# A change to a kernel

A Trainium2 kernel in Tile. Each change is traced through the code before it is run; then its result is given, and at the end why.

## The inputs

From the reference program:

~~~python
D_MODEL = 1024
BATCH = 1
SEQ = 1024
DEPTH = 1
CONV_WIDTH = D_MODEL
CONV_K = 3
HEAD_DIM = 64
N_Q_HEADS = 8
N_KV_HEADS = 2
GQA_GROUP = N_Q_HEADS // N_KV_HEADS
WINDOW = 128
BLOCK = WINDOW
ROPE_THETA = 10000.0
Q_WIDTH = N_Q_HEADS * HEAD_DIM
KV_WIDTH = N_KV_HEADS * HEAD_DIM
D_FF = 2816
FFN_CONV_K = 3
EPS = 1e-5
IN_SIZES = (CONV_WIDTH, CONV_WIDTH, CONV_WIDTH, Q_WIDTH, KV_WIDTH, KV_WIDTH, D_MODEL, D_MODEL)
IN_WIDTH = sum(IN_SIZES)
IN_SPLITS = tuple(int(c) for c in np.cumsum(IN_SIZES)[:-1])
kernel_name = "hybrid_shortconv_swa_sinks_convffn"
_drawn_inputs = setup_inputs
def setup_inputs(seed: int = 0) -> dict:
    key = jax.random.key(seed)
    ks = jax.random.split(key, 20)
    f32 = jnp.float32
    def nrm(k, shape, scale):
        return jax.random.normal(k, shape, f32) * scale
    x = jax.random.normal(ks[0], (BATCH, SEQ, D_MODEL), f32)
    positions = jnp.broadcast_to(jnp.arange(SEQ, dtype=jnp.int32), (BATCH, SEQ))
    return {
        "x": x,
        "positions": positions,
        "norm_mix_w": 1.0 + nrm(ks[1], (DEPTH, D_MODEL), 0.02),
        "w_in": nrm(ks[2], (DEPTH, D_MODEL, IN_WIDTH), D_MODEL ** -0.5),
        "b_in": nrm(ks[3], (DEPTH, IN_WIDTH), 0.02),
        "conv_mix_w": nrm(ks[4], (DEPTH, CONV_K, CONV_WIDTH), CONV_K ** -0.5),
        "w_conv_out": nrm(ks[5], (DEPTH, CONV_WIDTH, D_MODEL), CONV_WIDTH ** -0.5),
        "w_attn_out": nrm(ks[6], (DEPTH, Q_WIDTH, D_MODEL), Q_WIDTH ** -0.5),
        "b_attn_out": nrm(ks[7], (DEPTH, D_MODEL), 0.02),
        "sinks": nrm(ks[8], (DEPTH, N_Q_HEADS), 1.0),
        "w_mix_out": nrm(ks[9], (DEPTH, D_MODEL, D_MODEL), D_MODEL ** -0.5),
        "norm_ffn_w": 1.0 + nrm(ks[10], (DEPTH, D_MODEL), 0.02),
        "w_ffn_up": nrm(ks[11], (DEPTH, D_MODEL, 2 * D_FF), D_MODEL ** -0.5),
        "ffn_conv_w": nrm(ks[12], (DEPTH, FFN_CONV_K, D_FF), FFN_CONV_K ** -0.5),
        "ffn_conv_b": nrm(ks[13], (DEPTH, D_FF), 0.02),
        "w_ffn_down": nrm(ks[14], (DEPTH, D_FF, D_MODEL), D_FF ** -0.5),
        "norm_final_w": 1.0 + nrm(ks[15], (D_MODEL,), 0.02),
    }
def setup_inputs(seed=0):
    import zlib
    import numpy as np
    out = dict(_drawn_inputs(seed))
    spreads = {}
    factors = {'norm_mix_w': 2.783,
     'b_attn_out': 44.096,
     'sinks': 64.0,
     'norm_ffn_w': 12.652,
     'ffn_conv_b': 17.574,
     'norm_final_w': 8.172,
     'b_in': 3.464}
    for name, (base, spread) in spreads.items():
        noise = np.random.default_rng([zlib.crc32(name.encode()), seed]).standard_normal(out[name].shape)
        drawn = base * np.exp(spread * noise) if base else spread * noise
        out[name] = __import__('jax').numpy.asarray(drawn.astype(out[name].dtype))
    for name, factor in factors.items():
        out[name] = (out[name] * factor).astype(out[name].dtype)
    return out
~~~

## The kernel

This version passes the check below. Lines that stand in the diff are not repeated here, as marked.

~~~python
from contextlib import ExitStack
import numpy as np
import concourse.bass as bass
import concourse.tile as tile
from concourse import mybir
from concourse._compat import with_exitstack
F32 = mybir.dt.float32
F32R = mybir.dt.float32r
I32 = mybir.dt.int32
AF = mybir.ActivationFunctionType
ALU = mybir.AluOpType
P = 128
D = 1024
T = 1024
KC = D // P
NT = T // P
DFF = 2816
NF = DFF // P
NG = NF // 2
# ... lines 20 to 25 stand in the diff
NEG = -3.0e38
COL_BIN = 0
COL_CW = COL_BIN + 46
COL_BAO = COL_CW + 24
COL_FW = COL_BAO + 8
COL_FB = COL_FW + 3 * NF
# ... lines 32 to 41 stand in the diff
def pieces_of_inv_two_pi(n):
    from fractions import Fraction
    rest = 1 / (2 * Fraction(314159265358979323846264338327950288419716939937510, 10 ** 50))
    out = []
    for _ in range(n):
        e = 0
        while rest * Fraction(2) ** e < 2 ** 11:
            e += 1
        k = int(rest * Fraction(2) ** e)
        out.append(float(Fraction(k) / Fraction(2) ** e))
        rest -= Fraction(k) / Fraction(2) ** e
    return out
@with_exitstack
def hybrid_kernel(ctx, tc, x, pos, cst, pcol, norms, w_in, w_ao, w_co, w_mix, w_up, w_down, out):
# ... lines 56 to 170 stand in the diff
            o = b ^ 1
            nc.gpsimd.dma_start(sw[b * 32:(b + 1) * 32], r[o * 32:(o + 1) * 32])
# ... lines 173 to 225 stand in the diff
            sink = pc(COL_SINK + 4 * g + c)
            nc.vector.tensor_tensor_reduce(
                out=p[:, c], in0=s[:, c], in1=masks[0 if n == 0 else 1], scale=SCALE, scalar=sink,
                op0=ALU.add, op1=ALU.max, accum_out=st[:, 0, c:c + 1])
        nc.vector.tensor_scalar_mul(st[:, 1], st[:, 0], -1.0)
# ... lines 231 to 324 stand in the diff
        nc.scalar.activation(gs, gemm_feat(unit(w_in[U_GC + j], f"gc{j}"), u, f"gc{j}"), AF.Sigmoid, bias=pc(COL_BIN + U_GC + j))
        return gs
    def merge(j, gs):
        nc.vector.tensor_mul(gs, gs, ycs[j])
        nc.vector.tensor_add(gs, gs, ms[j])
# ... lines 330 to 372 stand in the diff
        nc.vector.scalar_tensor_tensor(t[:, 1:], pa[:, :-1], pc(COL_FW + NF + i), t[:, 1:], op0=ALU.mult, op1=ALU.add)
# ... lines 374 to 399 stand in the diff
    return np.ascontiguousarray(v.transpose(2, 1, 0, 3)).reshape(len(starts), P, KC * P)
def _units_of_row_pairs(w):
    n = w.shape[0] // (2 * P)
    v = w.reshape(n, 2, P, 2, 512)
    return np.ascontiguousarray(v.transpose(0, 3, 2, 1, 4)).reshape(n, 2, P, 1024)
def _layout(x, positions, norm_mix_w, w_in, b_in, conv_mix_w, w_conv_out, w_attn_out, b_attn_out, sinks,
            w_mix_out, norm_ffn_w, w_ffn_up, ffn_conv_w, ffn_conv_b, w_ffn_down, norm_final_w):
    a = np.arange
    q0, k0 = 3 * D, 3 * D + 512
    starts = [np.concatenate([q0 + c * HD + a(HD), q0 + (4 + c) * HD + a(HD)]) for c in range(4)]
    starts += [k0 + a(P), k0 + P + a(P)]
    for base in (D, 2 * D, 0, k0 + 2 * P, k0 + 2 * P + D):
        starts += [base + j * P + a(P) for j in range(8)]
    win = _units_of_columns(w_in[0], starts)
    rows = np.concatenate([np.concatenate([c * HD + a(HD), (4 + c) * HD + a(HD)]) for c in range(4)])
    wao = w_attn_out[0][rows].reshape(4, P, 4, 2, P).transpose(2, 1, 3, 0, 4)
    ups = []
    for i in range(NF):
        ups += [i * P + a(P), DFF + i * P + a(P)]
    cols = [
        b_in[0][np.stack(starts, 1)],
        conv_mix_w[0].reshape(3 * 8, P).T,
        b_attn_out[0].reshape(8, P).T,
        ffn_conv_w[0].reshape(3 * NF, P).T,
        ffn_conv_b[0].reshape(NF, P).T,
        np.broadcast_to(sinks[0][None, :], (P, 8)),
    ]
    cst = np.zeros((P, N_CST), np.float32)
    cst[:, CST_ID:CST_ID + P] = np.eye(P, dtype=np.float32)
    q, k = a(P)[:, None], a(256)[None, :]
# ... lines 430 to 441 stand in the diff
        "w_in": win,
        "w_ao": wao.reshape(4, P, 1024),
        "w_co": _units_of_row_pairs(w_conv_out[0]),
        "w_mix": _units_of_row_pairs(w_mix_out[0]),
        "w_up": _units_of_columns(w_ffn_up[0], ups),
        "w_down": _units_of_row_pairs(w_ffn_down[0]),
    }
def kernel(**inputs):
    import concourse.bacc as _bacc
    from concourse.bass_utils import run_bass_kernel_spmd as _run
    laid = _layout(**{n: np.asarray(v) for n, v in inputs.items()})
    nc = _bacc.Bacc("TRN2", target_bir_lowering=False, num_devices=1)
    arrays, args = {}, []
    for name, v in laid.items():
        v = np.ascontiguousarray(v)
# ... lines 457 to 463 stand in the diff
~~~

## The check

Each version is built for the chip and then run in the instruction-level simulator with its race detector on. The run must end, and the outputs must be finite and agree with the reference within bounds. A version can fail by a data race, a semaphore race, a deadlock, NaN or inf, wrong values, a read of memory that it has not written, or a refusal by the build. The simulator fills memory that was never written with NaN and refuses most reads of bytes that still belong to an earlier tile. Tile gives a tile its slot at its first write; tiles of one tag take their slots in the order in which the code first writes them, while other ready work may be reordered; a deadlock over slots is found when the kernel is built.

## Change 1, to the kernel above

~~~diff
--- before.py
+++ after.py
@@ -20,6 +20,7 @@
 HD = 64
 WIN = 128
 EPS = 1e-5
+N_ACT = 18
 SCALE = HD ** -0.5
 MAGIC = 12582912.0
 TWO_PI = 6.283185307179586
@@ -32,10 +33,9 @@
 COL_SINK = COL_FB + NF
 N_COL = COL_SINK + 8
 CST_ID = 0
-CST_MASK = 128
-CST_FREQ = CST_MASK + 512
-CST_SIN = CST_FREQ + 1
-N_CST = CST_SIN + 1
+CST_FREQ = 128
+CST_MASK = CST_FREQ + 32
+N_CST = CST_MASK + 512
 U_Q, U_K, U_V = 0, 4, 5
 U_C, U_X, U_B = 6, 14, 22
 U_GC, U_GA = 30, 38
@@ -56,115 +56,208 @@
     nc = tc.nc
     const = ctx.enter_context(tc.tile_pool(name="const", bufs=1))
     big = ctx.enter_context(tc.tile_pool(name="big", bufs=1))
-    actp = ctx.enter_context(tc.tile_pool(name="actp", bufs=25))
+    midp = ctx.enter_context(tc.tile_pool(name="midp", bufs=2))
+    actp = ctx.enter_context(tc.tile_pool(name="actp", bufs=N_ACT))
     rawp = ctx.enter_context(tc.tile_pool(name="rawp", bufs=2))
     wp = ctx.enter_context(tc.tile_pool(name="wp", bufs=3))
-    small = ctx.enter_context(tc.tile_pool(name="small", bufs=4))
+    small = ctx.enter_context(tc.tile_pool(name="small", bufs=3))
     psum = ctx.enter_context(tc.tile_pool(name="psum", bufs=4, space=bass.MemoryType.PSUM))
     def act(name, dt=F32, shape=(P, T)):
         return actp.tile(list(shape), dt, name=name, tag="act")
+    def mid(name, dt=F32, shape=(P, 4, T)):
+        return midp.tile(list(shape), dt, name=name, tag="mid")
     def ps(name, shape=(P, T)):
         return psum.tile(list(shape), F32, name=name, tag="mm")
     cst_sb = const.tile([P, N_CST], F32, name="cst_sb")
     pcol_sb = const.tile([P, N_COL], F32, name="pcol_sb")
     ident = cst_sb[:, CST_ID:CST_ID + P]
     masks = [cst_sb[:, CST_MASK + 256 * i:CST_MASK + 256 * (i + 1)] for i in range(2)]
+    eps = const.tile([P, 1], F32, name="eps")
     def pc(i):
         return pcol_sb[:, i:i + 1]
     def norm_weights(i):
         wb = act(f"nw{i}")
         nc.scalar.dma_start(wb, norms[i:i + 1, :].broadcast_to([P, D]))
         return wb
-    def unit(src, name):
+    def load_unit(src, name):
         raw = rawp.tile([P, 1024], F32, name=f"raw_{name}", tag="raw")
         nc.sync.dma_start(raw, src)
-        hl = wp.tile([P, 2, 1024], F32R, name=f"w_{name}", tag="w")
-        nc.scalar.copy(hl[:, 0], raw)
-        nc.vector.tensor_sub(hl[:, 1], raw, hl[:, 0].bitcast(F32))
-        return hl
-    def split(src, hi, lo):
+        return raw
+    def split_unit(raw, name, spare=False, eng=None):
+        if spare:
+            hi, lo = act(f"wh_{name}", F32R), act(f"wl_{name}", F32R)
+        else:
+            hl = wp.tile([P, 2, 1024], F32R, name=f"w_{name}", tag="w")
+            hi, lo = hl[:, 0], hl[:, 1]
+        split(raw, hi, lo, eng)
+        return hi, lo
+    def unit(src, name, spare=False):
+        return split_unit(load_unit(src, name), name, spare)
+    def split(src, hi, lo, eng=None):
         nc.scalar.copy(hi, src)
-        nc.vector.tensor_sub(lo, src, hi.bitcast(F32))
+        (eng or nc.vector).tensor_sub(lo, src, hi.bitcast(F32))
     def mm3(dst, ah, al, bh, bl, first, last):
         nc.tensor.matmul(dst, ah, bh, start=first, stop=False)
         nc.tensor.matmul(dst, ah, bl, start=False, stop=False)
         nc.tensor.matmul(dst, al, bh, start=False, stop=last)
-    def rstd_of(xt, name):
-        junk = act(f"sq_{name}")
+    def rstd_of(sums, name):
         st = small.tile([P, 6], F32, name=f"st_{name}", tag="st")
-        nc.scalar.activation(junk, xt, AF.Square, accum_out=st[:, 0:1])
-        nc.vector.tensor_scalar(st[:, 1:2], st[:, 0:1], 1.0 / D, EPS, op0=ALU.mult, op1=ALU.add)
-        nc.scalar.activation(st[:, 2:3], st[:, 1:2], AF.Sqrt)
+        if len(sums) > 1:
+            nc.vector.tensor_add(st[:, 0:1], sums[0], sums[1])
+            sums = [st[:, 0:1]]
+        nc.scalar.activation(st[:, 2:3], sums[0], AF.Sqrt, bias=eps, scale=1.0 / D)
+        nc.vector.tensor_scalar(st[:, 1:2], sums[0], 1.0 / D, EPS, op0=ALU.mult, op1=ALU.add)
         nc.vector.reciprocal(st[:, 3:4], st[:, 2:3])
-        nc.vector.tensor_mul(st[:, 4:5], st[:, 3:4], st[:, 3:4])
-        nc.vector.tensor_mul(st[:, 4:5], st[:, 4:5], st[:, 1:2])
+        nc.vector.scalar_tensor_tensor(st[:, 4:5], st[:, 3:4], st[:, 1:2], st[:, 3:4], op0=ALU.mult, op1=ALU.mult)
         nc.vector.tensor_scalar(st[:, 4:5], st[:, 4:5], -0.5, 1.5, op0=ALU.mult, op1=ALU.add)
         nc.vector.tensor_mul(st[:, 5:6], st[:, 3:4], st[:, 4:5])
-        return st[:, 5:6], junk
-    def normed(xt, wb, u, t, name):
-        r, junk = rstd_of(xt, name)
-        nc.vector.scalar_tensor_tensor(junk, xt, r, wb, op0=ALU.mult, op1=ALU.mult)
+        return st[:, 5:6]
+    def square_sum(xt, junk, name):
+        ss = small.tile([P, 1], F32, name=f"ss_{name}", tag="ss", bufs=4)
+        nc.scalar.activation(junk, xt, AF.Square, accum_out=ss)
+        return ss
+    def norm_rows(xt, wb, name):
+        y = act(f"y_{name}")
+        r = rstd_of([square_sum(xt, y, name)], name)
+        nc.vector.scalar_tensor_tensor(y, xt, r, wb, op0=ALU.mult, op1=ALU.mult)
+        return y
+    def norm_cols(y, u, t, name):
         tp = ps(f"tp_{name}", (P, KC, P))
         for kc in range(KC):
-            nc.tensor.transpose(tp[:, kc], junk[:, kc * P:(kc + 1) * P], ident)
+            nc.tensor.transpose(tp[:, kc], y[:, kc * P:(kc + 1) * P], ident)
         cols = slice(t * P, (t + 1) * P)
         split(tp, u[:, 0, :, cols], u[:, 1, :, cols])
-    def gemm_feat(hl, u, name):
+    def gemm_part(acc, w, u, cols, kcs=range(KC)):
+        for kc in kcs:
+            f = slice(kc * P, (kc + 1) * P)
+            mm3(acc[:, cols], w[0][:, f], w[1][:, f], u[:, 0, kc, cols], u[:, 1, kc, cols], kc == 0, kc == KC - 1)
+    halves = [slice(h * 512, (h + 1) * 512) for h in range(2)]
+    def gemm_feat(w, u, name):
         acc = ps(f"ps_{name}")
-        for h in range(2):
-            cols = slice(h * 512, (h + 1) * 512)
-            for kc in range(KC):
-                f = slice(kc * P, (kc + 1) * P)
-                mm3(acc[:, cols], hl[:, 0, f], hl[:, 1, f], u[:, 0, kc, cols], u[:, 1, kc, cols], kc == 0, kc == KC - 1)
+        for cols in halves:
+            gemm_part(acc, w, u, cols)
         return acc
-    nc.scalar.dma_start(cst_sb, cst)
-    nc.scalar.dma_start(pcol_sb, pcol)
-    wb = norm_weights(0)
-    posi = act("posi", I32)
-    u = big.tile([P, 2, KC, T], F32R, name="u1", tag="u")
-    xts = []
-    for t in range(NT):
-        xt = act(f"x_{t}")
-        nc.sync.dma_start(xt, x[t * P:(t + 1) * P, :])
-        xts.append(xt)
-    for t in range(NT):
-        normed(xts[t], wb, u, t, f"a{t}")
-    nc.scalar.dma_start(posi, pos.broadcast_to([P, T]))
-    def rope_tables():
+    def rope_angles():
         v = nc.vector
         c = pieces_of_inv_two_pi(5)
-        ang, a1r, rr, f, acc = act("ang"), act("a1", F32R), act("rr"), act("f"), act("turn")
-        a1 = a1r.bitcast(F32)
-        v.tensor_copy(acc, posi)
-        v.tensor_scalar_mul(ang, acc, cst_sb[:, CST_FREQ:CST_FREQ + 1])
+        tmp = act("rt", F32, (P, 4, NT, 32))
+        ang, rr, f, acc = [tmp[:, i] for i in range(4)]
+        a1r, ri = act("rt_a1", F32R, (P, NT, 32)), act("rt_i", I32, (P, NT, 32))
+        a1, a2 = a1r.bitcast(F32), ang
+        v.tensor_copy(posf, posi)
+        v.tensor_mul(ang, posf.unsqueeze(2).broadcast_to([P, NT, 32]),
+                     cst_sb[:, CST_FREQ:CST_FREQ + 32].unsqueeze(1).broadcast_to([P, NT, 32]))
         v.tensor_copy(a1r, ang)
         v.tensor_sub(ang, ang, a1)
-        a2 = ang
         v.tensor_scalar_mul(f, a1, c[0])
-        ri = act("ri", I32)
         v.tensor_copy(ri, f)
         v.tensor_copy(rr, ri)
         v.tensor_sub(acc, f, rr)
-        for a, ci in ((a2, c[0]), (a1, c[1]), (a2, c[1]), (a1, c[2])):
+        yield
+        for i, (a, ci) in enumerate(((a2, c[0]), (a1, c[1]), (a2, c[1]), (a1, c[2]))):
             v.tensor_scalar(rr, a, ci, MAGIC, op0=ALU.mult, op1=ALU.add)
             v.tensor_scalar_sub(rr, rr, MAGIC)
             v.scalar_tensor_tensor(f, a, ci, rr, op0=ALU.mult, op1=ALU.subtract)
             v.tensor_add(acc, acc, f)
+            if i == 1:
+                yield
+        yield
         for a, ci in ((a2, c[2]), (a1, c[3]), (a2, c[3]), (a1, c[4])):
             v.scalar_tensor_tensor(acc, a, ci, acc, op0=ALU.mult, op1=ALU.add)
         v.tensor_scalar_add(f, acc, MAGIC)
         v.tensor_scalar_sub(f, f, MAGIC)
-        v.tensor_sub(acc, acc, f)
-        sin = act("sin")
-        nc.scalar.activation(sin, acc, AF.Sin, scale=cst_sb[:, CST_SIN:CST_SIN + 1])
+        v.tensor_sub(ang, acc, f)
         v.tensor_scalar_add(acc, acc, 0.25)
         v.tensor_scalar_add(f, acc, MAGIC)
         v.tensor_scalar_sub(f, f, MAGIC)
-        v.tensor_sub(acc, acc, f)
-        cos = act("cos")
-        nc.scalar.activation(cos, acc, AF.Sin, scale=TWO_PI)
-        return cos, sin
-    def rope(acc, col, name):
+        v.tensor_sub(rr, acc, f)
+        sint, cost = act("sint", F32, (P, NT, 2, 2, 32)), act("cost", F32, (P, NT, 2, 2, 32))
+        for i in range(2):
+            for dst, src, sign in ((cost, rr, 1), (sint, ang, 2 * i - 1)):
+                nc.scalar.activation(dst[:, :, :, i], src.unsqueeze(2).broadcast_to([P, NT, 2, 32]), AF.Sin, scale=sign * TWO_PI)
+        tables.extend([cost, sint])
+        yield
+    def rope_table(src, name):
+        tp = ps(f"tp_{name}", (P, NT, P))
+        for t in range(NT):
+            nc.tensor.transpose(tp[:, t], src[:, t].rearrange("p a b f -> p (a b f)"), ident)
+        dst = act(name)
+        nc.scalar.copy(dst, tp.rearrange("p t q -> p (t q)"))
+        return dst
+    posi = const.tile([P, NT], I32, name="posi")
+    posf = const.tile([P, NT], F32, name="posf")
+    u = big.tile([P, 2, KC, T], F32R, name="u1", tag="u")
+    tables = []
+    angles = rope_angles()
+    xts, ys, early, ps_early = {}, {}, {}, {}
+    def load_x(t):
+        xts[t] = act(f"x_{t}")
+        nc.sync.dma_start(xts[t], x[t * P:(t + 1) * P, :])
+    def rows_of(t):
+        ys[t] = norm_rows(xts[t], wb, f"a{t}")
+    def cols_of(t):
+        norm_cols(ys[t], u, t, f"a{t}")
+    def part(name, qt):
+        if qt == 0:
+            ps_early[name] = ps(f"ps_{name}")
+        gemm_part(ps_early[name], early[name], u, slice(qt * 256, (qt + 1) * 256))
+    with tc.manual_schedule():
+        nc.vector.memset(eps, EPS)
+        warm = small.tile([P, 1], F32, name="warm", tag="warm", bufs=1)
+        nc.scalar.activation(warm, eps, AF.Sqrt)
+        load_x(0)
+        nc.gpsimd.dma_start(posi, pos)
+        wb = act("nw0")
+        nc.sync.dma_start(wb, norms[0:1, :].broadcast_to([P, D]))
+        load_x(1)
+        nc.sync.dma_start(cst_sb[:, :CST_MASK], cst[:, :CST_MASK])
+        raw_k = load_unit(w_in[U_K], "k")
+        load_x(2)
+        load_x(3)
+        raw_q0 = load_unit(w_in[U_Q], "q0")
+        load_x(4)
+        rows_of(0)
+        rows_of(1)
+        cols_of(0)
+        early["k"] = split_unit(raw_k, "k", eng=nc.gpsimd)
+        cols_of(1)
+        raw_q1 = load_unit(w_in[U_Q + 1], "q1")
+        load_x(5)
+        load_x(6)
+        load_x(7)
+        nc.sync.dma_start(pcol_sb, pcol)
+        nc.sync.dma_start(cst_sb[:, CST_MASK:], cst[:, CST_MASK:])
+        rows_of(2)
+        early["q0"] = split_unit(raw_q0, "q0")
+        rows_of(3)
+        part("k", 0)
+        cols_of(2)
+        early["q1"] = split_unit(raw_q1, "q1")
+        rows_of(4)
+        part("q0", 0)
+        cols_of(3)
+        next(angles)
+        rows_of(5)
+        part("q1", 0)
+        part("k", 1)
+        cols_of(4)
+        rows_of(6)
+        part("q0", 1)
+        cols_of(5)
+        next(angles)
+        rows_of(7)
+        part("q1", 1)
+        part("k", 2)
+        cols_of(6)
+        part("q0", 2)
+        cols_of(7)
+        next(angles)
+        part("q1", 2)
+        next(angles)
+        for name in ("k", "q0", "q1"):
+            part(name, 3)
+        w_q2 = unit(w_in[U_Q + 2], "q2")
+    def rope(acc, col, name, hi, lo):
         r, sw, q = act(f"r_{name}"), act(f"sw_{name}"), act(f"q_{name}")
         nc.scalar.activation(r, acc, AF.Identity, bias=pc(col))
         for b in range(4):
@@ -173,53 +266,42 @@
         nc.vector.tensor_mul(q, r, cos)
         nc.vector.tensor_mul(sw, sw, sin)
         nc.vector.tensor_add(q, q, sw)
-        hi, lo = act(f"h_{name}", F32R), act(f"l_{name}", F32R)
         split(q, hi, lo)
-        return hi, lo
-    ps_q0 = gemm_feat(unit(w_in[U_Q], "q0"), u, "q0")
-    ps_q1 = gemm_feat(unit(w_in[U_Q + 1], "q1"), u, "q1")
-    cos, sin = rope_tables()
-    qs = [rope(ps_q0, COL_BIN + U_Q, "q0"), rope(ps_q1, COL_BIN + U_Q + 1, "q1")]
-    kk = rope(gemm_feat(unit(w_in[U_K], "k"), u, "k"), COL_BIN + U_K, "k")
+    kh, kl = act("kh", F32R), act("kl", F32R)
+    qh, ql = mid("qh", F32R), mid("ql", F32R)
+    ps_early["q2"] = gemm_feat(w_q2, u, "q2")
+    cos, sin = rope_table(tables[0], "cos"), rope_table(tables[1], "sin")
+    rope(ps_early["k"], COL_BIN + U_K, "k", kh, kl)
+    for i in range(4):
+        if i == 3:
+            ps_early["q3"] = gemm_feat(unit(w_in[U_Q + 3], "q3"), u, "q3")
+        rope(ps_early[f"q{i}"], COL_BIN + U_Q + i, f"q{i}", qh[:, i], ql[:, i])
     pv = gemm_feat(unit(w_in[U_V], "v"), u, "v")
     vraw = act("vraw")
     nc.scalar.activation(vraw, pv, AF.Identity, bias=pc(COL_BIN + U_V))
+    gas = [None] * 8
+    def half_gate(j, h, box={}):
+        if h == 0:
+            box["w"] = unit(w_in[U_GA + j], f"ga{j}")
+            box["acc"] = ps(f"ps_ga{j}")
+        gemm_part(box["acc"], box["w"], u, halves[h])
+        if h == 1:
+            gas[j] = act(f"ga{j}")
+            nc.scalar.activation(gas[j], box["acc"], AF.Identity, bias=pc(COL_BIN + U_GA + j))
+    half_gate(0, 0)
     tv = ps("tv", (P, NT, P))
     for t in range(NT):
         nc.tensor.transpose(tv[:, t], vraw[:, t * P:(t + 1) * P], ident)
     vh, vl = act("vh", F32R, (P, NT, P)), act("vl", F32R, (P, NT, P))
     split(tv, vh, vl)
-    for i in (2, 3):
-        qs.append(rope(gemm_feat(unit(w_in[U_Q + i], f"q{i}"), u, f"q{i}"), COL_BIN + U_Q + i, f"q{i}"))
-    def conv_c(i):
-        c = act(f"c{i}")
-        nc.scalar.activation(c, gemm_feat(unit(w_in[U_C + i], f"c{i}"), u, f"c{i}"), AF.Identity, bias=pc(COL_BIN + U_C + i))
-        return c
-    def conv_x(i, c):
-        px = gemm_feat(unit(w_in[U_X + i], f"x{i}"), u, f"x{i}")
-        nc.vector.scalar_tensor_tensor(c, px, pc(COL_BIN + U_X + i), c, op0=ALU.add, op1=ALU.mult)
-        t = act(f"cv{i}")
-        nc.vector.tensor_scalar_mul(t, c, pc(COL_CW + 2 * 8 + i))
-        nc.vector.scalar_tensor_tensor(t[:, 1:], c[:, :-1], pc(COL_CW + 8 + i), t[:, 1:], op0=ALU.mult, op1=ALU.add)
-        nc.vector.scalar_tensor_tensor(t[:, 2:], c[:, :-2], pc(COL_CW + i), t[:, 2:], op0=ALU.mult, op1=ALU.add)
-        return t
-    def conv_b(i, t):
-        pb = gemm_feat(unit(w_in[U_B + i], f"b{i}"), u, f"b{i}")
-        nc.vector.scalar_tensor_tensor(t, pb, pc(COL_BIN + U_B + i), t, op0=ALU.add, op1=ALU.mult)
-        hi, lo = act(f"zh{i}", F32R), act(f"zl{i}", F32R)
-        split(t, hi, lo)
-        return hi, lo
-    o_raw = [act(f"o{c}") for c in range(4)]
-    def attn_a(n, g):
+    last = {}
+    def attn_scores(n, g):
         rows = slice(g * HD, (g + 1) * HD)
         w0 = max(0, n - 1) * P
         s = ps(f"s{n}{g}", (P, 4, 256))
-        kh, kl = kk
+        qc, kc = slice(n * P, (n + 1) * P), slice(w0, w0 + 256)
         for c in range(4):
-            qh, ql = qs[c]
-            qc = slice(n * P, (n + 1) * P)
-            kc = slice(w0, w0 + 256)
-            mm3(s[:, c], qh[rows, qc], ql[rows, qc], kh[rows, kc], kl[rows, kc], True, True)
+            mm3(s[:, c], qh[rows, c, qc], ql[rows, c, qc], kh[rows, kc], kl[rows, kc], True, True)
         p = act(f"p{n}{g}", F32, (P, 4, 256))
         st = small.tile([P, 5, 4], F32, name=f"sm{n}{g}", tag="sm")
         for c in range(4):
@@ -231,94 +313,107 @@
         for c in range(4):
             nc.scalar.activation(p[:, c], p[:, c], AF.Exp, bias=st[:, 1, c:c + 1], accum_out=st[:, 2, c:c + 1])
         nc.vector.tensor_add(st[:, 3], st[:, 1], pcol_sb[:, COL_SINK + 4 * g:COL_SINK + 4 * g + 4])
-        nc.scalar.activation(st[:, 4], st[:, 3], AF.Exp)
+        last["exp"] = nc.scalar.activation(st[:, 4], st[:, 3], AF.Exp).ins
         nc.vector.tensor_add(st[:, 2], st[:, 2], st[:, 4])
         nc.vector.reciprocal(st[:, 3], st[:, 2])
         nc.vector.tensor_mul(p, p, st[:, 3].unsqueeze(2).broadcast_to([P, 4, 256]))
         return p
-    def attn_b(n, g, p):
-        rows = slice(g * HD, (g + 1) * HD)
-        n0 = max(0, n - 1)
+    def attn_keys(n, g, p):
         pt = ps(f"pt{n}{g}", (P, 2, 4, P))
         for k2 in range(2):
             for c in range(4):
                 nc.tensor.transpose(pt[:, k2, c], p[:, c, k2 * P:(k2 + 1) * P], ident)
         hi, lo = act(f"ph{n}{g}", F32R, (P, 2, 4, P)), act(f"pl{n}{g}", F32R, (P, 2, 4, P))
         split(pt, hi, lo)
+        return hi, lo
+    def attn_values(n, g, hi, lo):
+        rows = slice(g * HD, (g + 1) * HD)
+        n0 = max(0, n - 1)
         o = ps(f"o{n}{g}", (P, 4, P))
         for k2 in range(2):
             mm3(o, vh[:, n0 + k2], vl[:, n0 + k2], hi[:, k2], lo[:, k2], k2 == 0, k2 == 1)
-        for c in range(4):
-            eng = nc.scalar.copy if c % 2 else nc.vector.tensor_copy
-            eng(o_raw[c][rows, n * P:(n + 1) * P], o[rows, c])
+        qc = slice(n * P, (n + 1) * P)
+        split(o[rows], qh[rows, :, qc], ql[rows, :, qc])
     steps = [(n, g) for n in range(NT) for g in range(2)]
-    zs = {}
-    cs = conv_c(0)
-    pend = []
-    fill = {2: lambda: conv_x(0, cs), 5: lambda: conv_b(0, fres[2])}
-    fres = {}
+    p = attn_scores(*steps[0])
+    half_gate(0, 1)
     for i, (n, g) in enumerate(steps):
-        pend.append((n, g, attn_a(n, g)))
-        if i in fill:
-            fres[i] = fill[i]()
-        if i == 8:
-            cs1 = conv_c(1)
-        if i == 11:
-            fres[i] = conv_x(1, cs1)
-        if len(pend) > 1:
-            attn_b(*pend.pop(0))
-    zs[0] = fres[5]
-    attn_b(*pend.pop(0))
-    zs[1] = conv_b(1, fres[11])
-    ohl = []
-    for c in range(4):
-        hi, lo = act(f"oh{c}", F32R), act(f"ol{c}", F32R)
-        split(o_raw[c], hi, lo)
-        ohl.append((hi, lo))
-    ms = []
+        if i + 1 < len(steps):
+            p_next = attn_scores(*steps[i + 1])
+        hl = attn_keys(n, g, p)
+        if i < 14:
+            half_gate(1 + i // 2, i % 2)
+        if i == 14:
+            w_c0 = unit(w_in[U_C], "c0")
+            ps_c0 = ps("ps_c0")
+            gemm_part(ps_c0, w_c0, u, halves[0])
+        if i == 15:
+            gemm_part(ps_c0, w_c0, u, halves[1])
+        attn_values(n, g, *hl)
+        p = p_next
+    def conv_c(i, acc=None):
+        if acc is None:
+            acc = gemm_feat(unit(w_in[U_C + i], f"c{i}"), u, f"c{i}")
+        c = act(f"c{i}")
+        nc.scalar.activation(c, acc, AF.Identity, bias=pc(COL_BIN + U_C + i))
+        return c
+    def conv_x(i, c):
+        px = gemm_feat(unit(w_in[U_X + i], f"x{i}"), u, f"x{i}")
+        nc.vector.scalar_tensor_tensor(c, px, pc(COL_BIN + U_X + i), c, op0=ALU.add, op1=ALU.mult)
+        t = act(f"cv{i}")
+        nc.vector.tensor_scalar_mul(t, c, pc(COL_CW + 2 * 8 + i))
+        nc.vector.scalar_tensor_tensor(t[:, 1:], c[:, :-1], pc(COL_CW + 8 + i), t[:, 1:], op0=ALU.mult, op1=ALU.add)
+        nc.vector.scalar_tensor_tensor(t[:, 2:], c[:, :-2], pc(COL_CW + i), t[:, 2:], op0=ALU.mult, op1=ALU.add)
+        return t
+    def conv_b(i, t, z):
+        pb = gemm_feat(unit(w_in[U_B + i], f"b{i}"), u, f"b{i}")
+        nc.vector.scalar_tensor_tensor(t, pb, pc(COL_BIN + U_B + i), t, op0=ALU.add, op1=ALU.mult)
+        split(t, z[:, i % 2, 0], z[:, i % 2, 1])
+    c = conv_c(0, ps_c0)
+    t_0 = conv_x(0, c)
+    ms = gas
     for q in range(4):
-        gas = []
-        for j in (2 * q, 2 * q + 1):
-            ga = act(f"ga{j}")
-            nc.scalar.activation(ga, gemm_feat(unit(w_in[U_GA + j], f"ga{j}"), u, f"ga{j}"), AF.Sigmoid, bias=pc(COL_BIN + U_GA + j))
-            gas.append(ga)
         wa = unit(w_ao[q], f"ao{q}")
         for jj in range(2):
             j = 2 * q + jj
+            with tc.issue_after(last["exp"]):
+                nc.scalar.activation(gas[j], gas[j], AF.Sigmoid)
             ya = ps(f"ya{j}")
-            for h in range(2):
-                cols = slice(h * 512, (h + 1) * 512)
+            for cols in halves:
                 for c in range(4):
                     f = slice((jj * 4 + c) * P, (jj * 4 + c + 1) * P)
-                    mm3(ya[:, cols], wa[:, 0, f], wa[:, 1, f], ohl[c][0][:, cols], ohl[c][1][:, cols], c == 0, c == 3)
-            nc.vector.scalar_tensor_tensor(gas[jj], ya, pc(COL_BAO + j), gas[jj], op0=ALU.add, op1=ALU.mult)
-            ms.append(gas[jj])
+                    mm3(ya[:, cols], wa[0][:, f], wa[1][:, f], qh[:, c, cols], ql[:, c, cols], c == 0, c == 3)
+            nc.vector.scalar_tensor_tensor(ms[j], ya, pc(COL_BAO + j), gas[j], op0=ALU.add, op1=ALU.mult)
     ycs = [None] * 8
-    def conv_out(gr):
-        for hc in range(2):
-            wc = unit(w_co[gr, hc], f"co{gr}{hc}")
-            for jj in range(4):
-                j = 4 * hc + jj
-                yp = ps(f"yp{gr}{j}")
-                for h in range(2):
-                    cols = slice(h * 512, (h + 1) * 512)
-                    for k2 in range(2):
-                        zh, zl = zs[2 * gr + k2]
-                        f = slice(k2 * 512 + jj * P, k2 * 512 + (jj + 1) * P)
-                        mm3(yp[:, cols], wc[:, 0, f], wc[:, 1, f], zh[:, cols], zl[:, cols], k2 == 0, k2 == 1)
-                if gr == 0:
-                    ycs[j] = act(f"yc{j}")
-                    nc.vector.tensor_copy(ycs[j], yp)
-                else:
-                    nc.vector.tensor_add(ycs[j], yp, ycs[j])
-    for gr in range(1, 4):
-        c = conv_c(2 * gr)
-        conv_out(gr - 1)
-        t = conv_x(2 * gr, c)
-        zs[2 * gr] = conv_b(2 * gr, t)
+    zs = [None] * 4
+    def conv_out(gr, hc):
+        wc = unit(w_co[gr, hc], f"co{gr}{hc}")
+        z = zs[gr]
+        for jj in range(4):
+            j = 4 * hc + jj
+            yp = ps(f"yp{gr}{j}")
+            for cols in halves:
+                for k2 in range(2):
+                    f = slice(k2 * 512 + jj * P, k2 * 512 + (jj + 1) * P)
+                    mm3(yp[:, cols], wc[0][:, f], wc[1][:, f], z[:, k2, 0, cols], z[:, k2, 1, cols], k2 == 0, k2 == 1)
+            if gr == 0:
+                ycs[j] = act(f"yc{j}")
+                nc.vector.tensor_copy(ycs[j], yp)
+            else:
+                nc.vector.tensor_add(ycs[j], yp, ycs[j])
+    for gr in range(4):
+        z = zs[gr] = mid(f"z{gr}", F32R, (P, 2, 2, T))
+        if gr == 0:
+            t = t_0
+        else:
+            c = conv_c(2 * gr)
+            conv_out(gr - 1, 0)
+            t = conv_x(2 * gr, c)
+            conv_out(gr - 1, 1)
+        conv_b(2 * gr, t, z)
         c = conv_c(2 * gr + 1)
         t = conv_x(2 * gr + 1, c)
-        zs[2 * gr + 1] = conv_b(2 * gr + 1, t)
+        conv_b(2 * gr + 1, t, z)
     merged = []
     def gate_conv(j):
         gs = act(f"gc{j}")
@@ -330,43 +425,64 @@
         hi, lo = act(f"mh{j}", F32R), act(f"ml{j}", F32R)
         split(gs, hi, lo)
         merged.append((hi, lo))
-    gs = gate_conv(0)
-    conv_out(3)
-    merge(0, gs)
-    for j in range(1, 8):
-        merge(j, gate_conv(j))
-    def token_group(pairs, w, gr, name, add, after=None):
-        wt = [unit(w[gr, hc], f"{name}{gr}{hc}") for hc in range(2)]
-        for t in range(NT):
-            yp = ps(f"{name}p{gr}{t}")
-            tok = slice(t * P, (t + 1) * P)
-            for hc in range(2):
-                for k2 in range(2):
-                    hi, lo = pairs[k2]
-                    f = slice(k2 * 512, (k2 + 1) * 512)
-                    dst = yp[:, hc * 512:(hc + 1) * 512]
-                    ah, al = hi[:, tok], lo[:, tok]
-                    nc.tensor.matmul(dst, ah, wt[hc][:, 0, f], start=k2 == 0, stop=False)
-                    nc.tensor.matmul(dst, ah, wt[hc][:, 1, f], start=False, stop=False)
-                    nc.tensor.matmul(dst, al, wt[hc][:, 0, f], start=False, stop=k2 == 1)
-            add(t, yp)
-            if after is not None:
-                after(t)
+    def token_tile(pairs, wts, t, name):
+        yp = ps(f"{name}_{t}")
+        tok = slice(t * P, (t + 1) * P)
+        for hc in range(2):
+            dst = yp[:, hc * 512:(hc + 1) * 512]
+            for k, (hi, lo) in enumerate(pairs):
+                wh, wl = wts[k // 2][hc]
+                f = slice((k % 2) * 512, (k % 2 + 1) * 512)
+                mm3(dst, hi[:, tok], lo[:, tok], wh[:, f], wl[:, f], k == 0, k == len(pairs) - 1)
+        return yp
+    def token_weights(w, gr, name, spare=False):
+        return [unit(w[gr, hc], f"{name}{gr}{hc}", spare) for hc in range(2)]
     x1 = [None] * NT
     def add_first(t, yp):
+        if t % 4 == 0:
+            x1m = mid(f"x1_{t // 4}")
+            for i in range(4):
+                x1[t + i] = x1m[:, i]
         xr = rawp.tile([P, D], F32, name=f"xr{t}", tag="raw")
         nc.sync.dma_start(xr, x[t * P:(t + 1) * P, :])
-        x1[t] = act(f"x1_{t}")
         nc.vector.tensor_add(x1[t], yp, xr)
     def add_next(t, yp):
         nc.vector.tensor_add(x1[t], yp, x1[t])
-    for gr in range(3):
-        token_group(merged[2 * gr:2 * gr + 2], w_mix, gr, "mx", add_first if gr == 0 else add_next)
+    def token_group(pairs, w, gr, name, add):
+        wts = [token_weights(w, gr, name)]
+        for t in range(NT):
+            add(t, token_tile(pairs, wts, t, f"{name}p{gr}"))
+    gs = gate_conv(0)
+    conv_out(3, 0)
+    gs1 = gate_conv(1)
+    conv_out(3, 1)
+    merge(0, gs)
+    merge(1, gs1)
+    for j in range(2, 4):
+        merge(j, gate_conv(j))
+    token_group(merged[0:2], w_mix, 0, "mx", add_first)
+    for j in range(4, 6):
+        merge(j, gate_conv(j))
+    token_group(merged[2:4], w_mix, 1, "mx", add_next)
+    for j in range(6, 8):
+        merge(j, gate_conv(j))
     wb = norm_weights(1)
     u2 = big.tile([P, 2, KC, T], F32R, name="u2", tag="u")
-    token_group(merged[6:8], w_mix, 3, "mx", add_next, lambda t: normed(x1[t], wb, u2, t, f"b{t}"))
-    def up(i):
-        return gemm_feat(unit(w_up[2 * i], f"up{i}"), u2, f"up{i}")
+    wts = [token_weights(w_mix, 2, "mx", True), token_weights(w_mix, 3, "mx")]
+    w_up0 = unit(w_up[0], "up0")
+    for t in range(NT):
+        add_next(t, token_tile(merged[4:8], wts, t, "mxp2"))
+        ys[t] = norm_rows(x1[t], wb, f"b{t}")
+        if t > 0:
+            norm_cols(ys[t - 1], u2, t - 1, f"b{t - 1}")
+    ps_up0, ps_ug0 = ps("ps_up0"), ps("ps_ug0")
+    gemm_part(ps_up0, w_up0, u2, halves[0])
+    w_ug0 = unit(w_up[1], "ug0")
+    gemm_part(ps_ug0, w_ug0, u2, halves[0], range(0, 4))
+    norm_cols(ys[7], u2, 7, "b7")
+    gemm_part(ps_ug0, w_ug0, u2, halves[0], range(4, 8))
+    gemm_part(ps_up0, w_up0, u2, halves[1])
+    gemm_part(ps_ug0, w_ug0, u2, halves[1])
     def conv_silu(i, pa):
         t = act(f"fa{i}")
         nc.scalar.activation(t, pa, AF.Identity, bias=pc(COL_FB + i), scale=pc(COL_FW + 2 * NF + i))
@@ -374,26 +490,37 @@
         nc.vector.scalar_tensor_tensor(t[:, 2:], pa[:, :-2], pc(COL_FW + i), t[:, 2:], op0=ALU.mult, op1=ALU.add)
         nc.scalar.activation(t, t, AF.Silu)
         return t
-    def gate_up(i, t):
-        pg = gemm_feat(unit(w_up[2 * i + 1], f"ug{i}"), u2, f"ug{i}")
+    def gate_up(i, t, pg=None):
+        if pg is None:
+            pg = gemm_feat(unit(w_up[2 * i + 1], f"ug{i}"), u2, f"ug{i}")
         nc.vector.tensor_mul(t, pg, t)
         hi, lo = act(f"hh{i}", F32R), act(f"hl{i}", F32R)
         split(t, hi, lo)
         return hi, lo
-    hs = {}
-    def final(t):
-        r, junk = rstd_of(x1[t], f"f{t}")
-        nc.vector.scalar_tensor_tensor(junk, x1[t], r, wb3, op0=ALU.mult, op1=ALU.mult)
-        nc.sync.dma_start(out[t * P:(t + 1) * P, :], junk)
+    def up(i):
+        return gemm_feat(unit(w_up[2 * i], f"up{i}"), u2, f"up{i}")
+    hs = [None] * NF
     for gr in range(NG):
-        a = conv_silu(2 * gr, up(2 * gr))
-        if gr > 0:
-            token_group([hs[2 * gr - 2], hs[2 * gr - 1]], w_down, gr - 1, "dn", add_next)
-        hs[2 * gr] = gate_up(2 * gr, a)
+        a = conv_silu(2 * gr, ps_up0 if gr == 0 else up(2 * gr))
+        if 0 < gr < NG - 1:
+            token_group(hs[2 * gr - 2:2 * gr], w_down, gr - 1, "dn", add_next)
+        hs[2 * gr] = gate_up(2 * gr, a, ps_ug0 if gr == 0 else None)
         a = conv_silu(2 * gr + 1, up(2 * gr + 1))
         hs[2 * gr + 1] = gate_up(2 * gr + 1, a)
-    wb3 = norm_weights(2)
-    token_group([hs[NF - 2], hs[NF - 1]], w_down, NG - 1, "dn", add_next, final)
+    wb = norm_weights(2)
+    wts = [token_weights(w_down, NG - 2, "dn", True), token_weights(w_down, NG - 1, "dn")]
+    for t in range(NT):
+        yp = token_tile(hs[NF - 4:], wts, t, "dnp")
+        y = act(f"y_f{t}")
+        parts = halves if t == NT - 1 else [slice(0, T)]
+        sums = []
+        for i, cols in enumerate(parts):
+            nc.vector.tensor_add(x1[t][:, cols], yp[:, cols], x1[t][:, cols])
+            sums.append(square_sum(x1[t][:, cols], y[:, cols], f"f{t}{i}"))
+        r = rstd_of(sums, f"f{t}")
+        for cols in parts:
+            nc.vector.scalar_tensor_tensor(y[:, cols], x1[t][:, cols], r, wb[:, cols], op0=ALU.mult, op1=ALU.mult)
+            nc.sync.dma_start(out[t * P:(t + 1) * P, cols], y[:, cols])
 def _units_of_columns(w, starts):
     cols = np.concatenate([np.asarray(s) for s in starts])
     v = w[:, cols].reshape(KC, P, len(starts), P)
@@ -430,12 +557,11 @@
     cst[:, CST_MASK:CST_MASK + 256] = np.where(k <= q, 0.0, NEG)
     rel = q + P - k
     cst[:, CST_MASK + 256:CST_MASK + 512] = np.where((rel >= 0) & (rel < WIN), 0.0, NEG)
-    expo = -(2 * (a(P) % 32)).astype(np.float32) / np.float32(HD)
-    cst[:, CST_FREQ] = np.power(np.float64(10000.0), expo.astype(np.float64)).astype(np.float32)
-    cst[:, CST_SIN] = np.where(a(P) % 64 < 32, -TWO_PI, TWO_PI)
+    expo = -(2.0 * a(32)) / HD
+    cst[:, CST_FREQ:CST_FREQ + 32] = np.power(10000.0, expo).astype(np.float32)
     return {
         "x": x[0],
-        "pos": positions,
+        "pos": positions.reshape(NT, P).T,
         "cst": cst,
         "pcol": np.concatenate(cols, axis=1),
         "norms": np.stack([norm_mix_w[0], norm_ffn_w[0], norm_final_w]),
@@ -457,7 +583,7 @@
         arrays[f"in_{name}"] = v
         args.append(nc.dram_tensor(f"in_{name}", v.shape, mybir.dt.from_np(v.dtype), kind="ExternalInput").ap())
     args.append(nc.dram_tensor("out_0", (T, D), F32, kind="ExternalOutput").ap())
-    with tile.TileContext(nc) as tc:
+    with tile.TileContext(nc, schedule_with_timeline_sim=True) as tc:
         hybrid_kernel(tc, *args)
     r = _run(nc, [arrays], core_ids=[0])
     return np.asarray(r.results[0]["out_0"]).reshape(1, T, D)
~~~

### Trace

1. Hunks in order.
- Constants: `N_ACT = 18`; `CST_FREQ` becomes 32 columns at 128, masks at 160, `N_CST` = 672.
- Pools: new `midp` (2 slots of 16 KiB, tag `mid`), `actp` 25 to 18, `small` 4 to 3, new tags `ss` and `warm`, new tile `eps`.
- Helpers: `unit` splits into load and split, with `spare` weights in `act`; `rstd_of` takes sums; `gemm_part` is new.
- RoPE angles are computed token-major and transposed on TensorE.
- A `manual_schedule` prologue holds PSUM tiles k, q0, q1 over quarters.
- Attention writes its output into `qh`/`ql`; gates are interleaved; z and x1 move to `mid`; the final groups take four pairs.
- Host: `pos` is (128, 8); new scheduler flag.

2. SBUF per partition. u 2·8·1024·4 = 65536; mid 32768; act 18·4096 = 73728; raw 8192; w 3·8192 = 24576; sum 204800. const: 2688 + `pcol_sb` (46+24+8+66+22+8 = 174 columns, 696) + 4 + 32 + 32 = 3452. small: 3·24 + 3·80 + 16 + 4 = 332. Total 208584, against about 208 KiB (212992) usable by the Trainium skill, "SBUF — State Buffer". Padding of about 16 small slots has about 4,200 bytes of room. The old total was 65536 + 102400 + 8192 + 24576 = 200704 plus constants. It fits unless the padding is coarse.

3. Prologue, PSUM (4 slots of 2 banks). First writes: tp_a0, tp_a1, ps_k, tp_a2, ps_q0, tp_a3, ps_q1, tp_a4 to tp_a7. Three are held and one slot rotates; each tp is freed by its `split`, which needs no PSUM. `part(name, qt)` reads tokens 2qt and 2qt+1: k0 follows `cols_of(1)`, k1 `cols_of(3)`, k2 `cols_of(5)`, quarter 3 `cols_of(7)`. Quarters 0 and 1 share a bank, but quarter 0 has finished all 8 kc before quarter 1's start clears the bits, and the data stay.

4. Prologue, `w` and `raw`. raw_q1 needs raw_k freed by the k split, issued just before it. k, q0, q1 fill the three `w` slots; w_q2 is written after `part(name, 3)`, which frees them.

5. Prologue, `act`. x0, nw0, x1 to x4, y0, y1 make 8; x5 to x7 make 11; y2 to y4 at most 14; rt, rt_a1, rt_i at most 17, with x0 to x4 and y0 to y3 already releasable. It stays under 18.

6. The generator. Yields: after the first part, at `i == 1`, after the loop, at the end; four `next(angles)` calls reach the last, so `tables` is filled. `posi` and the frequency columns are loaded before the first call; `eps` is memset before any Sqrt. The layout (head, half, 32) transposes to 128 features; the sign `2 * i - 1` is −1 for the first 32 of each 64, as the old `CST_SIN`. `pos[p, t]` is token t·128+p.

7. After the prologue: are PSUM slots left for the RoPE tables? The lines are:
`ps_early["q2"] = gemm_feat(w_q2, u, "q2")`
`cos, sin = rope_table(tables[0], "cos"), rope_table(tables[1], "sin")`
`rope(ps_early["k"], ...)`
ps_k, ps_q0 and ps_q1 are unread; ps_q2 takes the fourth slot; tp_cos is the fifth live tile of tag `mm`. The only reader of ps_k is `nc.scalar.activation(r, acc, AF.Identity, bias=pc(col))`, which needs `pcol_sb` and a slot for r_k, not `cos`. Ready work may be reordered, but tiles of one tag are first written in code order.

8. That order in tag `act`. `kh` and `kl` are created first but are written in the `split` at the end of `rope`. The `cos` tile is first written by `nc.scalar.copy(dst, tp...)` in `rope_table`, then `sin`, then r_k. So r_k cannot be written before `cos`; `cos` needs tp_cos; tp_cos needs an `mm` slot. The four holders are read only by the activations writing r_k, r_q0, r_q1, r_q2, all `act` tiles written later in the code than `cos` and `sin`. No holder can be released, and the cycle closes: tp_cos waits for ps_k's release, which waits for r_k, which waits for `cos`, which waits for tp_cos. The old code held only ps_q0 and ps_q1 and built its tables without PSUM. This is a deadlock over slots, found at build.

9. Recount of the holders. The pool line is `psum ... bufs=4`, and `ps` always gives tag `mm`; (P, T) fp32 is 4096 bytes, 2 banks, so 4 slots use all 8 banks. tp_a7 is released by its split, and that slot goes to ps_q2, which is first written before tp_cos in code order. The middle lines of `rope` shown read only `r`; they do not touch `acc`. The count stands at five needed, four present.

10. Attention, briefly. `attn_values` overwrites `qh[rows, :, qc]` after the scores of the same (n, g) have read it; later steps read other rows or columns. PSUM live: s, pt, gate accumulator, o, at most 4. The `act` load at the end is kh, kl, vh, vl, 8 gates, 2 p, ph, pl = 16. `split(o[rows], ...)` keeps the same partitions for both inputs.

11. Conv phase. z0 takes a `mid` slot once the `ya` matmuls have read `qh`. z2 waits for z0, read by `conv_out(0, ·)` earlier in code. `act` in gr 0: 8 ms, c, t; afterwards 8 ms + 8 yc + c + t = 18, exactly full, and c is freed in `conv_x` before the next pair.

12. Merge phase. 16 + gc0 + gc1 = 18. `merge(0)` finishes its mul and add, freeing yc0 and ms0 for mh0 and ml0; each merge frees three tiles and takes two. Gate 2 finds 16 live. Last mix group: 8 merged + wb + 4 spare + 2 y = 15; `w` holds mx30, mx31, up0 = 3. w_ug0 gets a slot freed by the last `token_tile`. ps_up0, ps_ug0 and tp_b7 are 3; `halves[0]` covers tokens 0 to 3 only, so it does not need b7.

13. FFN tail. gr 1 to 9 add groups 0 to 8; groups 9 and 10 use `hs[18:]` with their weights. All 11 are added once.

14. Weighing. Steps 7 to 9 give a slot cycle on every schedule that keeps first writes of a tag in code order. Only a space or operand refusal (step 2, or the GpSimd write to a float32r tile, on which the Trainium skill does not say) could come earlier, and neither is shown by the printed lines. The forecast is a deadlock reported at build.

Verdict before the run: it deadlocks (chance of passing: 22 in 100).

### Result

The version deadlocked.

~~~text
DeadlockException: Deadlock detected!
Tile tp_cos_697 (needed by I-698, InstMatmult from kernel.py::183) is waiting for a slot of tag 'mm' of pool 'psum' (bufs=4); all of that tag's slots are held by ps_k_190, ps_q0_240, ps_q1_298, ps_q2_648.
Tile w_ga1_1036 (needed by I-1037, InstTensorCopy from kernel.py::97) is waiting for a slot of tag 'w' of pool 'wp' (bufs=3); all of that tag's slots are held by w_ga0_896, w_q3_773, w_v_840.
Tile raw_ga3_1350 (needed by I-1351, InstDMACopy from kernel.py::84) is waiting for a slot of tag 'raw' of pool 'rawp' (bufs=2); all of that tag's slots are held by raw_ga1_1034, raw_ga2_1192.
If the tiles on a line above must be live at the same time, raise bufs= for their tag or give some of them another tag.
  line 586, in kernel: with tile.TileContext(nc, schedule_with_timeline_sim=True) as tc:
~~~

## Trying a fix

Steps 7 to 9 found this fault. In the first line of the message, `tp_cos_697` is the fifth tile of tag 'mm' against `bufs=4`, and `ps_k_190`, `ps_q0_240`, `ps_q1_298` and `ps_q2_648` are step 8's holders. The `w_ga1_1036` and `raw_ga3_1350` lines are downstream waits.

~~~diff
--- before.py
+++ after.py
@@ -270,6 +270,6 @@
     kh, kl = act("kh", F32R), act("kl", F32R)
     qh, ql = mid("qh", F32R), mid("ql", F32R)
+    cos, sin = rope_table(tables[0], "cos"), rope_table(tables[1], "sin")
     ps_early["q2"] = gemm_feat(w_q2, u, "q2")
-    cos, sin = rope_table(tables[0], "cos"), rope_table(tables[1], "sin")
     rope(ps_early["k"], COL_BIN + U_K, "k", kh, kl)
     for i in range(4):
~~~

With only `ps_k`, `ps_q0` and `ps_q1` held, `tp_cos`, `tp_sin` and then `ps_q2` take the fourth slot in turn; each table copy releases it without needing a rope result. The `act` tiles keep their order, and `rope` on k then frees the slot that later work needs. Later counts reach 18 of 18 in `act` but close. The remaining risk is a fault hidden behind this one, for example in the values. Chance of passing: 82 in 100.

The patched version passed the check.

The run confirms that building both tables before `ps_q2` removes the slot cycle and that the check finds no second fault behind it; the patched version was not run on a chip. The patch cures the fault and keeps the change. It gives up only the place of the q2 matmuls ahead of the table transposes. Writing `r` for k before `rope_table` would be another place to mend.

## Why change 1 failed

The deciding rule is stated with the check: tiles of one tag are first written in code order, so `r` could not overtake `cos`. The earlier kernel held two accumulators at its tables and built them without PSUM. More slots are no cure: the Trainium skill, "PSUM — Partial Sum Buffer", gives 8 banks of 2 KiB, and five 4096-byte tiles need 10.

On a chip. The build stops while the instructions are being ordered, so no program exists and nothing reaches a chip.

The trace in hindsight. Steps 7 to 9 decided the case and hold. The sums of step 2 recount to 204800, 3452, 332 and 208584 bytes. Its fit rested on a guess about padding, and step 14 left open a refusal of the GpSimd write to a float32r tile. The patched version keeps the pools and the `eng=nc.gpsimd` split and passed, so the check refuses neither. Steps 10 to 13 named no second fault; the failing version never ran those parts, and the patched version ran them without one.

To carry over. When a change holds tiles of a tag, such as PSUM accumulators, across a new user of that tag, count the live tiles against `bufs` at that user's first write. Where the count is over `bufs`, check that some holder can be released without the waiting tile: its readers must not write tiles of a tag whose earlier first write depends on that tile.
